# A change to a kernel

A Trainium2 kernel in raw Bass. Each change is traced through the code before it is run; then its result is given, and at the end why.

## The inputs

From the reference program:

~~~python
D_MODEL = 1024
BATCH = 1
SEQ = 256
DEPTH = 2
DEC_BATCH = 8
DEC_SEQ = 8
PAST_LEN = 1024
PAGE_SIZE = 128
N_A_LAYERS = DEPTH // 2
SSM_GROUP = 16
N_GROUPS = D_MODEL // SSM_GROUP
SSM_STATE = 64
DT_MIN = 1e-3
DT_MAX = 1e-1
N_HEADS = 16
HEAD_DIM = D_MODEL // N_HEADS
N_KV_HEADS = 4
GQA_GROUP = N_HEADS // N_KV_HEADS
CMP_BLOCK = 32
CMP_STRIDE = 16
CMP_HIDDEN = 2 * HEAD_DIM
SEL_BLOCK = 64
N_SEL = 16
WINDOW = 512
WIN_QBLOCK = 128
SEL_QBLOCK = 32
ROPE_THETA = 10000.0
D_FF = 2816
CONV_WIDTH = 3
EPS = 1e-6
NEG = -1e30
kernel_name = 'yoco_s5_nsa_convffn_step'
~~~

The reference program's inputs, by name, type and shape:

~~~text
x_prompt: float32 [1, 256, 1024]
x_sample: float32 [8, 8, 1024]
cache_nsa_paged: float32 [80, 128, 4, 4, 64]
cache_nsa_window: float32 [8, 512, 2, 4, 64]
state_ssm_re: float32 [1, 8, 64, 64]
state_ssm_im: float32 [1, 8, 64, 64]
state_ffn_conv: float32 [2, 8, 2, 5632]
page_table: int32 [8, 8]
c_prompt: float32 [1, 1024]
c_sample: float32 [8, 1024]
norm_pre: float32 [2, 2, 1024]
norm_post: float32 [2, 2, 1024]
w_mod: float32 [2, 2, 1024, 3072]
b_mod: float32 [2, 2, 3072]
ssm_lam_re: float32 [1, 64, 64]
ssm_lam_im: float32 [1, 64, 64]
ssm_log_dt: float32 [1, 64]
ssm_b_re: float32 [1, 64, 64, 16]
ssm_b_im: float32 [1, 64, 64, 16]
ssm_c_re: float32 [1, 64, 16, 64]
ssm_c_im: float32 [1, 64, 16, 64]
ssm_d: float32 [1, 1024]
w_glu: float32 [1, 1024, 1024]
b_glu: float32 [1, 1024]
ffn_w_up: float32 [2, 1024, 5632]
ffn_conv_w: float32 [2, 3, 5632]
ffn_conv_b: float32 [2, 5632]
ffn_w_down: float32 [2, 2816, 1024]
norm_kv: float32 [1024]
w_mod_kv: float32 [1024, 2048]
b_mod_kv: float32 [2048]
w_kv: float32 [1024, 1536]
cmp_pe: float32 [2, 32, 64]
cmp_w1: float32 [2, 2048, 128]
cmp_b1: float32 [2, 128]
cmp_w2: float32 [2, 128, 64]
w_qg: float32 [1, 1024, 1072]
w_o: float32 [1, 1024, 1024]
~~~

## The kernel

This version passes the check below. Parts that the changes do not touch are left out, as marked.

~~~python
from contextlib import ExitStack
import concourse.bass as bass
from concourse import mybir
P = 128
D, SEQ, DB, DS, PAST, PAGE = 1024, 256, 8, 8, 1024, 128
NH, KVH, GQA, HD = 16, 4, 4, 64
T = SEQ + DB * DS
NB = 1 + DB
KT = D // P
ST = 32
FT = 22
NPG = PAST // PAGE
WIN = 512
NC, NCP = 63, 15
# ... lines 15 to 20 left out
RING = 3
# ... lines 22 to 30 left out
VEC = [("norm_pre", 32), ("norm_post", 32), ("norm_kv", 8), ("b_mod", 112), ("ssm_d", 8), ("b_glu", 8),
# ... lines 32 to 37 stand in the diff
    AX = mybir.AxisListType.X
    ctx = ExitStack()
    with ctx:
        sems = {}
        def S(name):
            if name not in sems:
                sems[name] = ctx.enter_context(nc.semaphore(name))
            return sems[name]
        def sb(name, cols, dt=F32, rows=P):
# ... lines 47 to 58 stand in the diff
        vc = sb("vc", NB * 256)[:, :].rearrange("p (b n) -> p b n", b=NB)
        cmp_bias = sb("cmp_bias", 2)[:, :]
        eps = sb("eps", 1)[:, :]
# ... lines 62 to 68 stand in the diff
            return PS[:, i, :]
        def table(t, cols):
            out, at = {}, 0
# ... lines 72 to 75 left out
        C = table(consts, CONST)
        V = table(vec, VEC)
        ident = C["ident"]
# ... lines 79 to 83 left out
        def carver():
            at = [0]
            def carve(cols):
                v = arena[:, at[0]:at[0] + cols]
                at[0] += cols
                assert at[0] <= AR, at[0]
                return v
            return carve
        carve = carver()
# ... lines 93 to 96 left out
        HG = carve(2 * KVH * NC).rearrange("p (s h n) -> p s h n", s=2, h=KVH)
        E = carve(2 * ST * 32).rearrange("p (e s n) -> p e s n", e=2, s=ST)
# ... lines 99 to 108 stand in the diff
        decay4, t1, t2, z = unit(decay), unit(t1f), unit(t2f), unit(zf)
        VS = [unit(v) for v in VSf]
# ... lines 111 to 114 left out
        h0 = t2f[:, 0:512].rearrange("p (e s b) -> p e s b", e=2, s=ST)
# ... lines 116 to 145 stand in the diff
        rt1 = PT[:, 0:T]
# ... lines 147 to 163 left out
        stream, place = [], {}
        def add_chunk(name, loads, used_by, used_at):
            place[name] = len(stream)
            stream.append((name, loads, used_by, used_at))
        def whole(src):
            n = src.shape[-1]
            return [(lambda s, n=n: s[:, 0:n], src, None)]
        units = 2 * 8
        for j in range(6):
            add_chunk(f"mod{j}", whole(dram["w_mod"][j]), "mod_mm", j + 1)
        mod_of_unit = []
# ... lines 175 to 181 left out
        mod_bank = [5, 6, 5, 6, 5, 6] + [5] * 22
# ... lines 183 to 188 left out
        def ffn_chunks(l):
            for j in range(11):
                add_chunk(f"up{l}_{j}", whole(dram["w_up"][11 * l + j]), f"up{l}_mm", 2 * j + 2)
            for j in range(8):
                add_chunk(f"down{l}_{j}", whole(dram["w_down"][8 * l + j]), f"down{l}_mm", j + 1)
        ffn_chunks(0)
# ... lines 195 to 203 stand in the diff
            loads.append((lambda s: s[:, 2048:3072], dram["win_k"][b], None))
            add_chunk(f"k{b}", loads, "s_mm", NPJ + b + 1)
        def v_chunk(b):
            loads = [(lambda s, j=j: s[:, 256 * j:256 * j + 256], "pool_v", NPG * b + j) for j in range(NPG)]
# ... lines 208 to 217 left out
        landed = []
        slot_count = [0] * RING
        for n, (_, loads, _, _) in enumerate(stream):
            slot_count[n % RING] += 16 * len(loads)
            landed.append(slot_count[n % RING])
        def arrived(eng, name):
            n = place[name]
# ... lines 225 to 232 stand in the diff
        NV = [(5 if kind == "sample" else 3) for kind, _, _ in jobs]
        NPR = [(2 if kind == "sample" else 9) for kind, _, _ in jobs]
# ... lines 235 to 242 stand in the diff
            def page(i):
                return sp.value_load(pages[0:1, i:i + 1], min_val=0, max_val=dram["pool_v"].shape[0] - 1)
            def chunk(name):
                n = place[name]
                _, loads, _, _ = stream[n]
                if n >= RING:
                    _, _, used_by, used_at = stream[n - RING]
# ... lines 250 to 291 left out
                                 ).then_inc(S(f"xt{u % 2}_in"), 16)
# ... lines 293 to 298 stand in the diff
            for n in range(first_after, len(stream)):
                name = stream[n][0]
                chunk(name)
                if name == "kv0":
                    sp.wait_ge(S("conv_rows0"), 2 * FT)
# ... lines 304 to 310 stand in the diff
            sp.wait_ge(S("conv_rows1"), 2 * FT)
            sp.dma_start(dram["out_conv"][1], conv_rows.rearrange("p j a b r -> p (j a b r)")).then_inc(S("out_conv"), 16)
            sp.wait_ge(S("x_done3"), KT + 1)
            sp.dma_start(dram["out_y"], x).then_inc(S("out_y"), 16)
            sp.wait_ge(S("out_ssm"), 16)
            sp.wait_ge(S("out_conv"), 32)
            sp.wait_ge(S("out_kv"), 16)
# ... lines 318 to 331 stand in the diff
                    if k == 0:
# ... lines 333 to 336 left out
                mm.then_inc(S("sum"), 1)
# ... lines 338 to 368 stand in the diff
            for q in range(16):
# ... lines 370 to 386 left out
            def hidden(u):
                e = u // DB
                if u % DB == 0:
                    pe.wait_ge(S("w1_in"), 16 * (e + 1))
                    if e == 1:
                        pe.wait_ge(S("hid_ev"), u)
                    for l in range(16):
                        mm = pe.matmul(PS[:, 6, 500:501], w1[:, l, :], pe_[:, e, l:l + 1], start=(l == 0), stop=(l == 15))
                    mm.then_inc(S("pb_mm"), 1)
                    pe.wait_ge(S("pb_ev"), e + 1)
                pe.wait_ge(S(f"xt{u % 2}_in"), 16 * NPG * (u // 2 + 1))
                if u >= 1:
                    pe.wait_ge(S("hid_ev"), u)
                for l in range(16):
                    mm = pe.matmul(PS[:, 6, 0:KVH * NC], w1[:, l, :], XT[:, u % 2, :, l:l + 8 * (NC - 1) + 1:8],
                                   start=(l == 0), stop=(l == 15))
                mm.then_inc(S("hid_mm"), 1)
# ... lines 404 to 415 left out
            def outputs_of(u):
# ... lines 417 to 423 left out
                        mm = pe.matmul(PS[r:r + 32, 4, 0:T], CX[:, e, 2 * u + i, :], VS[u % 2][:, i, e, :], start=(e == 0), stop=(e == 1))
# ... lines 425 to 448 stand in the diff
                pe.matmul(PS[:, 4 + i % 2, 0:T], C["rot"], src, start=True, stop=True).then_inc(S("rope_mm"), 1)
            pe.wait_ge(S("kv_ev"), 12)
# ... lines 451 to 453 left out
            for e in range(2):
                for hd in range(KVH):
                    for par in range(2):
                        hp = hd % 2
# ... lines 458 to 466 left out
            pe.wait_ge(S("hp_ev"), 2)
# ... lines 468 to 470 left out
            mm.then_inc(S("pkc_mm"), 1)
# ... lines 472 to 507 stand in the diff
            pe.wait_ge(S("gate_ev"), 1)
# ... lines 509 to 549 left out
            def turned(j):
                kind, a, qt = jobs[j]
                sc = SC[j % 2]
                pe.wait_ge(S("p_ready"), before(NPR, j + 1))
                if kind == "prompt":
                    K = P * (qt + 1)
                    cols = [[(base + g * K + P * kt, P) for g in range(GQA)] for base in (0, 1024) for kt in range(qt + 1)]
                    cols.append([(2048 + NCP * g, NCP) for g in range(GQA)])
                    groups = [[(sc[:, c:c + n], n) for c, n in grp] for grp in cols]
# ... lines 559 to 570 stand in the diff
                    mm.then_inc(S("tr_mm"), 1)
            def values(j):
                kind, a, qt = jobs[j]
                if j >= 1:
                    pe.wait_ge(S("o_ev"), before(NOE, j))
                pe.wait_ge(S("tr_ev"), evacs_before[j + 1])
                if kind == "prompt":
                    hp = a % 2
                    out = PS[64 * hp:64 * hp + 64, 7, :]
                    ops = [(VT[:, kt, 256 * sl + HD * a:256 * sl + HD * a + HD], P) for sl in range(2) for kt in range(qt + 1)]
# ... lines 581 to 583 left out
                else:
                    vs = arrived(pe, f"v{a}")
# ... lines 586 to 592 stand in the diff
                                           start=(n == 0), stop=(n == len(ops) - 1))
                mm.then_inc(S("pv_mm"), 1)
            scores(0)
            for j in range(len(jobs)):
                if j + 1 < len(jobs):
# ... lines 598 to 605 stand in the diff
            sums(8)
        @block.scalar
        def _(act):
            def squares(r, src, ready, count):
                act.wait_ge(S(ready), count)
                act.activation(h[:, 0:4, :], src[:, 0:4, :], ACT.Square).then_inc(S("sqa"), 1)
            def root(r):
# ... lines 613 to 621 stand in the diff
                for m in range(4):
                    tile = mod_tile[j] + m
                    act.activation(mod[:, tile, :], PS[:, mod_bank[j], NB * m:NB * m + NB], ACT.Identity,
                                   bias=b_mod[:, tile:tile + 1]).then_inc(S("mod_ev"), 1)
            def tiles_out(tag, dst, n, ev, scale=1.0, banks=(0, 1, 2, 3)):
                for m in range(n):
                    act.wait_ge(S(f"{tag}_mm"), m + 1)
                    act.activation(dst[:, m, :], PS[:, banks[m % len(banks)], 0:T], ACT.Copy, scale=scale).then_inc(S(ev), 1)
            def ffn(l):
                act.wait_ge(S(f"ext_zero{l}"), 3)
                for j in range(FT):
# ... lines 633 to 639 left out
                    act.activation(e[:, :, 2:2 + SEQ], pair[:, :, 0:SEQ], ACT.Copy).then_inc(S(f"up_ev{l}"), 1)
                    act.activation(e[:, :, 2 + SEQ:].rearrange("p a (b r) -> p a b r", b=DB)[:, :, :, 2:],
                                   pair[:, :, SEQ:T].rearrange("p a (b r) -> p a b r", b=DB), ACT.Copy).then_inc(S(f"up_ev{l}"), 1)
# ... lines 643 to 663 stand in the diff
            act.activation(pr["mag"], pr["lrdt"], ACT.Exp).then_inc(S("mag"), 1)
            act.wait_ge(S("phases"), 2)
            act.activation(E[:, 1], phase_sin, ACT.Sin, scale=TWO_PI_IN).then_inc(S("trig"), 1)
            act.activation(E[:, 0], phase_cos, ACT.Sin, scale=TWO_PI_IN).then_inc(S("trig"), 1)
# ... lines 668 to 676 left out
            def hidden(u):
                e = u // DB
                if u % DB == 0:
                    act.wait_ge(S("pb_mm"), e + 1)
                    act.activation(cmp_bias[:, e:e + 1], PS[:, 6, 500:501], ACT.Identity, bias=V["cmp_b1"][:, e:e + 1]).then_inc(S("pb_ev"), 1)
                    act.wait_ge(S("pb_ev"), e + 1)
                act.wait_ge(S("hid_mm"), u + 1)
                if u >= 2:
                    act.wait_ge(S("kc_mm"), u - 1)
                act.activation(HG[:, u % 2].rearrange("p h n -> p (h n)"), PS[:, 6, 0:KVH * NC], ACT.Gelu_apprx_tanh,
                               bias=cmp_bias[:, e:e + 1]).then_inc(S("hid_ev"), 1)
# ... lines 688 to 694 left out
            def last_states(u):
                act.wait_ge(S("s_ready"), u + 1)
                v = VS[u % 2]
                act.activation(FS[:, 2 * u:2 * u + 2, :, 0], v[:, :, :, SEQ - 1], ACT.Copy).then_inc(S("last_states"), 1)
                act.activation(FS[:, 2 * u:2 * u + 2, :, 1:], v[:, :, :, SEQ + DS - 1::DS], ACT.Copy).then_inc(S("last_states"), 1)
            def gelu(f):
# ... lines 701 to 713 stand in the diff
            last_states(units - 1)
# ... lines 715 to 731 left out
            tiles_out("kv", KV, 12, "kv_ev")
            for e in range(2):
                act.wait_ge(S("pair_mm"), e + 1)
                act.activation(XP[:, KVH * e:KVH * e + KVH, :].rearrange("p h n -> p (h n)"), bank(e), ACT.Copy).then_inc(S("pair_ev"), 1)
            for e in range(2):
                act.wait_ge(S("pcmp_mm"), e + 1)
                act.activation(HP[:, e, :], PS[:, 2 + e, 0:KVH * NCP], ACT.Gelu_apprx_tanh, bias=cmp_bias[:, e:e + 1]).then_inc(S("hp_ev"), 1)
# ... lines 739 to 753 stand in the diff
                sc, s = SC[j % 2], j % 2
# ... lines 755 to 757 left out
                if kind == "prompt":
                    K = P * (qt + 1)
# ... lines 760 to 764 left out
                else:
                    for i, v in enumerate((sc[:, 0:1032], sc[:, 1032:1552])):
                        act.activation(v, v, ACT.Exp, bias=nmax[:, s, i:i + 1], accum_out=ssum[:, s, i:i + 1]).then_inc(S("exp"), 1)
                for n in range(NG[j]):
                    G = groups_before[j] + n
                    act.wait_ge(S("tr_mm"), G + 1)
# ... lines 771 to 777 stand in the diff
                        rows = NCP if kind == "prompt" and n == NG[j] - 1 else P
                        act.activation(PT[0:rows, 512 * n:512 * n + 512], PS[0:rows, bk, :], ACT.Copy).then_inc(S("tr_ev"), 1)
                act.wait_ge(S("pv_mm"), j + 1)
                if kind == "prompt":
                    hh, hp = a // 2, a % 2
# ... lines 783 to 801 left out
        def _(pool):
            pool.memset(eps, EPS).then_inc(S("eps"), 1)
            pool.memset(BX, 0.0).then_inc(S("zeroed"), 1)
# ... lines 805 to 810 stand in the diff
# ... lines 811 to 824 left out
                    pool.tensor_tensor(grid(pt1), fine(x1), coarse(x2), ALU.mult).then_inc(S("pool_chain"), 1)
                    pool.tensor_tensor(grid(pt2), fine(y1), coarse(y2), ALU.mult).then_inc(S("pool_chain"), 1)
# ... lines 827 to 877 left out
        def _(dve):
            chain, posted = [0], {}
            def link(ins):
                chain[0] += 1
                ins.then_inc(S("dve_chain"), 1)
                dve.wait_ge(S("dve_chain"), chain[0])
            def post(ins, name, own=True):
                posted[name] = posted.get(name, 0) + 1
                ins.then_inc(S(name), 1)
                if own:
                    dve.wait_ge(S(name), posted[name])
            def tt(out, a, b, op):
                return dve.tensor_tensor(out, a, b, op)
# ... lines 891 to 895 left out
            def samples(v):
                return v[:, :, SEQ:T].rearrange("p k (b t) -> p k b t", b=DB)
# ... lines 898 to 907 stand in the diff
# ... lines 908 to 915 left out
            def norm_weights(tile, pre, post_):
# ... lines 917 to 919 left out
                if post_ is not None:
                    g_ = mod[:, tile + 16:tile + 24, :]
                    link(tt(g_, g_, post_.unsqueeze(2).broadcast_to([P, KT, NB]), ALU.mult))
            def ts(out, a, s1, s2, op0, op1=None):
# ... lines 924 to 951 stand in the diff
            post(tt(pr["lrdt"], lr, pr["dt"], ALU.mult), "lrdt")
# ... lines 953 to 986 left out
            link(tt(pr["z_re"], pr["u"], pr["v"], ALU.add))
# ... lines 988 to 993 stand in the diff
# ... lines 994 to 1015 left out
            dve.wait_ge(S("x_in"), 16)
# ... lines 1017 to 1020 left out
# ... lines 1021 to 1026 stand in the diff
            def sine(s):
# ... lines 1028 to 1032 left out
            for u in range(units):
# ... lines 1034 to 1051 left out
                link(tt(v[:, :, 0, :], t1[:, :, 0, :], t2[:, :, 1, :], ALU.subtract))
# ... lines 1053 to 1072 stand in the diff
            inverse(3)
            added(3, 40, 1)
# ... lines 1075 to 1080 stand in the diff
                link(tt(dst, src, C["cos"], ALU.mult))
                post(tt(dst, dst, rt1, ALU.add), "roped")
            for i, m in enumerate((4, 5, 8, 9)):
# ... lines 1084 to 1089 stand in the diff
            dve.wait_ge(S("spread_mm"), 1)
# ... lines 1091 to 1119 left out
            for j, (kind, a, qt) in enumerate(jobs):
# ... lines 1121 to 1126 left out
                if kind == "prompt":
                    K = P * (qt + 1)
# ... lines 1129 to 1156 left out
                if kind == "prompt":
# ... lines 1158 to 1161 left out
                    for br in (1, 2):
                        for g in range(GQA):
                            i = 4 * br + g
                            post(ts(views[br][:, g, :], views[br][:, g, :], fac[:, s, i:i + 1], None, ALU.mult), "p_ready", own=False)
# ... lines 1166 to 1171 stand in the diff
            added(6, 64, 2)
# ... lines 1173 to 1178 stand in the diff
            inverse(8)
            added(8, 88, 3)
def _weight_chunks(w, group):
    K, M = w.shape
    kt, mt = K // P, M // P
# ... lines 1184 to 1193 left out
    half = HD // 2
# ... lines 1195 to 1284 left out
    up = pairs(i["ffn_w_up"])
# ... lines 1286 to 1296 left out
    conv = o["out_conv"].reshape(2, P, FT, 2, NB, 2).transpose(0, 4, 5, 3, 2, 1).reshape(2, NB, 2, 2 * FT * P)
# ... lines 1298 to 1312 left out
    dram = {n: nc.dram_tensor(n, a.shape, _mybir.dt.from_np(a.dtype), kind="ExternalInput").ap() for n, a in arrays.items()}
    for n, shape in _OUTS.items():
        dram[n] = nc.dram_tensor(n, shape, _mybir.dt.float32, kind="ExternalOutput").ap()
# ... lines 1316 to 1318 left out
~~~

## The check

Each version is built for the chip and then run in the instruction-level simulator with its race detector on. The run must end, and the outputs must be finite and agree with the reference within bounds. A version can fail by a data race, a semaphore race, a deadlock, NaN or inf, wrong values, a read of memory that it has not written, or a refusal by the build. The simulator fills memory that was never written with NaN and refuses most reads of bytes that still belong to an earlier tile.

## Change 1, to the kernel above

~~~diff
--- before.py
+++ after.py
@@ -32,6 +32,7 @@
        ("conv_w", 264), ("conv_b", 88), ("cmp_pe", 32), ("cmp_b1", 2), ("cmp_w2", 128)]
 def build_step(nc, dram):
     F32 = mybir.dt.float32
+    BF16 = mybir.dt.bfloat16
     I32 = mybir.dt.int32
     ALU = mybir.AluOpType
     ACT = mybir.ActivationFunctionType
@@ -47,12 +48,20 @@
             return ctx.enter_context(nc.sbuf_tensor(name, [rows, cols], dt))
         consts = sb("consts_sb", sum(n for _, n in CONST))
         vec = sb("vec_sb", sum(n for _, n in VEC))
-        x = sb("x_sb", KT * T)[:, :].rearrange("p (k t) -> p k t", t=T)
-        h = sb("h_sb", KT * T)[:, :].rearrange("p (k t) -> p k t", t=T)
+        x_sb, h_sb = sb("x_sb", KT * T), sb("h_sb", KT * T)
+        x = x_sb[:, :].rearrange("p (k t) -> p k t", t=T)
+        h = h_sb[:, :].rearrange("p (k t) -> p k t", t=T)
+        def parts(v, n):
+            return v.bitcast(BF16).rearrange("p (k e t) -> p k e t", k=n, e=2)
+        hb = parts(h_sb[:, :], KT)
         wk = sb("wk_sb", KT * T)[:, :].rearrange("p (k t) -> p k t", t=T)
         ring = sb("ring", RING * SLOT)[:, :].rearrange("p (s n) -> p s n", n=SLOT)
+        ring_hi = ring.rearrange("p s n -> p (s n)").bitcast(BF16).rearrange("p (s n e) -> p s n e", s=RING, e=2)[:, :, :, 1]
+        lo = sb("lo", 2 * 1024)[:, :].bitcast(BF16).rearrange("p (s n) -> p s n", s=2)
         mod = sb("mod", 112 * NB)[:, :].rearrange("p (m b) -> p m b", b=NB)
-        silc = sb("silc", KT * NB)[:, :].rearrange("p (k b) -> p k b", b=NB)
+        silc_sb = sb("silc", 2 * KT * NB)
+        silc = silc_sb[:, 0:KT * NB].rearrange("p (k b) -> p k b", b=NB)
+        silb = silc_sb[:, KT * NB:].bitcast(BF16).rearrange("p (e k b) -> p e k b", e=2, b=NB)
         rinv = sb("rinv", T)[:, :]
         rroot = sb("rroot", T)[:, :]
         kcT = sb("kcT", NB * 2 * NC)[:, :].rearrange("p (b e n) -> p b e n", b=NB, e=2)
@@ -62,7 +71,7 @@
         conv_rows = sb("conv_rows", 2 * FT * 2 * NB)[:, :].rearrange("p (j a b r) -> p j a b r", a=2, b=NB, r=2)
         pages = sb("pages", DB * NPG, I32, rows=1)
         prefix = sb("prefix_sb", 2 * FT * 2 * DB)[:, :].rearrange("p (j a b r) -> p j a b r", a=2, b=DB, r=2)
-        AR = 23400
+        AR = 20850
         arena = sb("arena", AR)
         PS = ctx.enter_context(nc.psum_tensor("PS", [P, 8, 512], F32))
         def bank(i):
@@ -99,10 +108,12 @@
         AH = carve(2 * ST * DB).rearrange("p (e s b) -> p e s b", e=2, s=ST)
         FS = carve(ST * 2 * NB).rearrange("p (s e b) -> p s e b", s=ST, e=2)
         SP_ = carve(24 * ST).rearrange("p (i s) -> p i s", s=ST)
-        TC = carve(2 * 2 * T).rearrange("p (s i t) -> p s i t", s=2, i=2)
-        TS = carve(2 * 2 * T).rearrange("p (s i t) -> p s i t", s=2, i=2)
+        TC = x_sb[:, 0:4 * T].rearrange("p (s i t) -> p s i t", s=2, i=2)
+        TS = x_sb[:, 4 * T:8 * T].rearrange("p (s i t) -> p s i t", s=2, i=2)
         decay = carve(4 * T)
-        t1f, t2f, zf = carve(4 * T), carve(4 * T), wk[:, 4:8, :].rearrange("p k t -> p (k t)")
+        t12 = carve(8 * T)
+        gb = parts(t12, KT)
+        t1f, t2f, zf = t12[:, 0:4 * T], t12[:, 4 * T:], wk[:, 4:8, :].rearrange("p k t -> p (k t)")
         VSf = [carve(4 * T), wk[:, 0:4, :].rearrange("p k t -> p (k t)")]
         def unit(v):
             return v.rearrange("p (i e t) -> p i e t", i=2, e=2)
@@ -116,30 +127,33 @@
         phase_sin = wk[:, 0:4, :].rearrange("p k t -> p (k t)")[:, 0:1024].rearrange("p (s n) -> p s n", n=32)
         phase_cos = wk[:, 4:8, :].rearrange("p k t -> p (k t)")[:, 0:1024].rearrange("p (s n) -> p s n", n=32)
         phase_tmp = t1f[:, 0:1024].rearrange("p (s n) -> p s n", n=32)
-        sig = t1f[:, 0:2 * T].rearrange("p (s t) -> p s t", s=2)
+        sig = VSf[0][:, 0:2 * T].rearrange("p (s t) -> p s t", s=2)
         lam = SP_[:, 0:2, :]
         ldt = SP_[:, 2, :]
         NP_ = ["dt", "lrdt", "th", "k", "thr", "phi", "phi_hi", "phi_lo", "mag", "a_re", "a_im", "den", "u", "v", "w", "z_re", "z_im",
                "zl_re", "zl_im", "q"]
         pr = {n: SP_[:, 3 + i, :] for i, n in enumerate(NP_)}
         carve = carver()
-        U = carve(FT * T).rearrange("p (j t) -> p j t", t=T)
+        U = parts(carve(FT * T), FT)
+        UF = carve(3 * T).rearrange("p (s t) -> p s t", s=3)
         XE = carve(3 * 2 * EXT).rearrange("p (s a t) -> p s a t", s=3, a=2)
         CV = carve(3 * 2 * CW).rearrange("p (s a t) -> p s a t", s=3, a=2)
         SG = carve(3 * CW).rearrange("p (s t) -> p s t", s=3)
         carve = carver()
         KV = carve(12 * T).rearrange("p (m t) -> p m t", t=T)
-        Qr = carve(KT * T).rearrange("p (m t) -> p m t", t=T)
+        qr_sb = carve(KT * T)
+        ob = parts(qr_sb, KT)
+        Qr = qr_sb.rearrange("p (m t) -> p m t", t=T)
         Qp = wk
         O = h
         QBr = carve(2 * DB * P).rearrange("p (e b n) -> p e b n", e=2, b=DB)
         SC1 = carve(2108)
         QBp = SC1[:, 0:2048].rearrange("p (e b n) -> p e b n", e=2, b=DB)
-        VN = carve(DB * 512).rearrange("p (b n) -> p b n", b=DB)
         VT = carve(2 * 512).rearrange("p (k n) -> p k n", k=2)
         SC0 = carve(2108)
         SC = [SC0, SC1]
         PT = carve(2560)
+        VN = PT[:, 1920:2432]
         small = carve(1390)
         XP = SC0[:, 0:1024].rearrange("p (h n) -> p h n", h=8)
         HP = SC0[:, 1024:1144].rearrange("p (s n) -> p s n", s=2)
@@ -195,9 +209,9 @@
         for j in range(3):
             add_chunk(f"kv{j}", whole(dram["w_kv"][j]), "kv_mm", 4 * j + 4)
         add_chunk("w1", [(lambda s, e=e: s[:, 2048 * e:2048 * e + 2048], dram["cmp_w1"][e], None) for e in range(2)], "pcmp_mm", 2)
+        add_chunk("gate", whole(dram["w_gate"]), "gate_mm", 3)
         for j in range(2):
             add_chunk(f"q{j}", whole(dram["w_q"][j]), "q_mm", 4 * j + 4)
-        add_chunk("gate", whole(dram["w_gate"]), "gate_mm", 3)
         def k_chunk(b):
             loads = [(lambda s, j=j: s[:, 0:2048].rearrange("p (e n) -> p e n", e=2)[:, :, PAGE * j:PAGE * j + PAGE],
                       "pool_k", NPG * b + j) for j in range(NPG)]
@@ -225,8 +239,8 @@
             eng.wait_ge(S(f"ring{n % RING}"), landed[n])
             return ring[:, n % RING, :]
         jobs = [("prompt", hd, qt) for hd in range(KVH) for qt in range(2)] + [("sample", b, 0) for b in range(DB)]
-        NG = [(4 if kind == "sample" else 3 + 2 * qt) for kind, _, qt in jobs]
-        NE = [(5 if kind == "sample" else n) for (kind, _, _), n in zip(jobs, NG)]
+        NG = [(5 if kind == "sample" else 3 + 2 * qt) for kind, _, qt in jobs]
+        NE = [(6 if kind == "sample" else n) for (kind, _, _), n in zip(jobs, NG)]
         groups_before = [sum(NG[:j]) for j in range(len(jobs) + 1)]
         evacs_before = [sum(NE[:j]) for j in range(len(jobs) + 1)]
         NX = [(2 if kind == "sample" else 12) for kind, _, _ in jobs]
@@ -235,8 +249,18 @@
         NOE = [(2 if kind == "sample" else 1) for kind, _, _ in jobs]
         def before(counts, j):
             return sum(counts[:j])
+        pieces = {}
+        for name, loads, _, _ in stream:
+            if name[0:3] in ("mod", "glu") or name[0:2] in ("up", "kv") or name[0] in "qo" or name[0:4] == "down":
+                for half in range(2):
+                    pieces[name, half] = len(pieces)
+        piece_list = list(pieces)
+        def piece_tiles(name):
+            return 11 if name[0:4] == "down" else 16
         nth_norm = {r: n + 1 for n, r in enumerate((0, 1, 2, 3, 4, 6, 7, 8))}
+        nth_split = {r: n + 1 for n, r in enumerate((2, 4, 5, 7))}
         nth_mod = {r: n + 1 for n, r in enumerate((0, 2, 4, 5, 7))}
+        down_banks = (6, 7, 0, 1)
         block = ctx.enter_context(nc.Block())
         @block.sync
         def _(sp):
@@ -293,6 +317,8 @@
             for j in range(2):
                 chunk(f"glu{j}")
             sp.dma_start(prefix, dram["prefix"][0].rearrange("p (j a b r) -> p j a b r", a=2, b=DB, r=2)).then_inc(S("prefix_in"), 16)
+            sp.wait_ge(S("s_ready"), units)
+            sp.dma_start(x, dram["x"]).then_inc(S("x_in"), 16)
             sp.wait_ge(S("last_states"), 2 * units)
             sp.dma_start(dram["out_ssm"], FS.rearrange("p s e b -> p (s e b)")).then_inc(S("out_ssm"), 16)
             first_after = place["up0_0"]
@@ -304,7 +330,7 @@
                     sp.dma_start(dram["out_conv"][0], conv_rows.rearrange("p j a b r -> p (j a b r)")).then_inc(S("out_conv"), 16)
                     sp.wait_ge(S("prefixed0"), FT)
                     sp.dma_start(prefix, dram["prefix"][1].rearrange("p (j a b r) -> p j a b r", a=2, b=DB, r=2)).then_inc(S("prefix_in"), 16)
-                if name == "q0":
+                if name == "gate":
                     sp.wait_ge(S("roped"), 4)
                     sp.wait_ge(S("kv_ev"), 12)
                     sp.dma_start(dram["out_kv"], KV).then_inc(S("out_kv"), 16)
@@ -318,14 +344,25 @@
             sp.wait_ge(S("out_y"), 16)
         @block.tensor
         def _(pe):
+            def product(out, name, tile, hi, low, start, stop):
+                n, per = place[name], piece_tiles(name)
+                p = pieces[name, tile // per]
+                if tile % per == 0:
+                    pe.wait_ge(S("lo_ready"), p + 1)
+                w = ring_hi[:, n % RING, P * tile:P * tile + P]
+                wl = lo[:, p % 2, P * (tile % per):P * (tile % per) + P]
+                mm = pe.matmul(out, wl, hi, start=start, stop=False)
+                if tile % per == per - 1:
+                    mm.then_inc(S("lo_used"), 1)
+                pe.matmul(out, w, hi, start=False, stop=False)
+                return pe.matmul(out, w, low, start=False, stop=stop)
             def modulation(j):
-                w = arrived(pe, f"mod{j}").rearrange("p (m k n) -> p m k n", m=4, k=KT)
                 if j >= 2:
                     pe.wait_ge(S("mod_ev"), 4 * (j - 1) if j < 6 else 4 * j)
                 for m in range(4):
                     for k in range(KT):
-                        mm = pe.matmul(PS[:, mod_bank[j], NB * m:NB * m + NB], w[:, m, k, :],
-                                       silc[:, k, :], start=(k == 0), stop=(k == KT - 1))
+                        mm = product(PS[:, mod_bank[j], NB * m:NB * m + NB], f"mod{j}", KT * m + k, silb[:, 0, k, :], silb[:, 1, k, :],
+                                     k == 0, k == KT - 1)
                 mm.then_inc(S("mod_mm"), 1)
             def sums(r):
                 for k in range(KT):
@@ -338,31 +375,35 @@
             def h_ready(r):
                 pe.wait_ge(S("hp"), KT * nth_mod[r])
                 pe.wait_ge(S("hs"), nth_mod[r])
-            def dense(tag, chunks, kt, rhs, per, banks, ev):
+            def dense(tag, chunks, kt, src, per, banks, ev, ready):
                 m = 0
                 for name in chunks:
-                    w = arrived(pe, name)[:, 0:per * kt * P].rearrange("p (m k n) -> p m k n", m=per, k=kt)
                     for i in range(per):
                         if m >= len(banks):
                             pe.wait_ge(S(ev), m - len(banks) + 1)
                         for k in range(kt):
-                            mm = pe.matmul(PS[:, banks[m % len(banks)], 0:T], w[:, i, k, :], rhs(k), start=(k == 0), stop=(k == kt - 1))
+                            if m == 0:
+                                pe.wait_ge(S(ready[0]), ready[1] + k + 1)
+                            mm = product(PS[:, banks[m % len(banks)], 0:T], name, kt * i + k, src[:, k, 0, :], src[:, k, 1, :],
+                                         k == 0, k == kt - 1)
                         mm.then_inc(S(f"{tag}_mm"), 1)
                         m += 1
+            def split_of(r):
+                return "h_lo", KT * (nth_split[r] - 1)
             def ffn(l):
-                h_ready((2, 7)[l])
+                ready = split_of((2, 7)[l])
                 for j in range(FT):
-                    w = arrived(pe, f"up{l}_{j // 2}").rearrange("p (m k n) -> p m k n", m=4, k=KT)
                     if j >= 3:
                         pe.wait_ge(S(f"up_ev{l}"), 2 * (j - 2))
                     for a in range(2):
                         for k in range(KT):
-                            mm = pe.matmul(PS[:, 2 * (j % 3) + a, 0:T], w[:, 2 * (j % 2) + a, k, :], h[:, k, :],
-                                           start=(k == 0), stop=(k == KT - 1))
+                            if j == 0 and a == 0:
+                                pe.wait_ge(S(ready[0]), ready[1] + k + 1)
+                            mm = product(PS[:, 2 * (j % 3) + a, 0:T], f"up{l}_{j // 2}", 16 * (j % 2) + KT * a + k,
+                                         hb[:, k, 0, :], hb[:, k, 1, :], k == 0, k == KT - 1)
                     mm.then_inc(S(f"up{l}_mm"), 1)
-                pe.wait_ge(S(f"u_done{l}"), 2 * FT)
-                dense(f"down{l}", [f"down{l}_{j}" for j in range(8)], FT, lambda k: U[:, k, :], 1, (0, 1, 2, 3), f"down{l}_ev")
-            pe.wait_ge(S("silc"), 1)
+                dense(f"down{l}", [f"down{l}_{j}" for j in range(8)], FT, U, 1, down_banks, f"down{l}_ev", (f"u_lo{l}", 0))
+            pe.wait_ge(S("silb"), 2)
             for j in range(6):
                 modulation(j)
             pe.wait_ge(S("bx_done"), 4)
@@ -425,24 +466,22 @@
                 mm.then_inc(S("y_mm"), 1)
             for u in range(units):
                 inputs_of(u)
+                hidden(u)
                 modulation(mod_of_unit[u][0])
-                hidden(u)
-                for j in mod_of_unit[u][1:]:
-                    modulation(j)
                 if u >= 1:
                     compressed(u - 1)
                     outputs_of(u - 1)
+                for j in mod_of_unit[u][1:]:
+                    modulation(j)
             compressed(units - 1)
             outputs_of(units - 1)
-            pe.wait_ge(S("g_ready"), KT)
-            dense("glu", ["glu0", "glu1"], KT, lambda k: h[:, k, :], 4, (0, 1, 2, 3), "glu_ev")
+            dense("glu", ["glu0", "glu1"], KT, gb, 4, (0, 1, 2, 3), "glu_ev", ("g_lo", 0))
             sums(1)
             sums(2)
             ffn(0)
             sums(3)
             sums(4)
-            h_ready(4)
-            dense("kv", ["kv0", "kv1", "kv2"], KT, lambda k: h[:, k, :], 4, (0, 1, 2, 3), "kv_ev")
+            dense("kv", ["kv0", "kv1", "kv2"], KT, hb, 4, (0, 1, 2, 3), "kv_ev", split_of(4))
             def rotated(i, src):
                 if i >= 2:
                     pe.wait_ge(S("rope_read"), i - 1)
@@ -472,36 +511,26 @@
             for hd in range(KVH):
                 mm = pe.matmul(PS[0:NCP, 7, HD * hd:HD * hd + HD], hp_[:, 1, hd, :], w2[:, 1, :], start=True, stop=True)
             mm.then_inc(S("pkc_mm"), 1)
-            for n in range(2 + DB):
-                bk = (0, 1, 2, 3)[n % 4]
-                if n < 4:
-                    pe.wait_ge(S("pair_ev"), 2)
-                    pe.wait_ge(S("hp_ev"), 2)
-                else:
-                    pe.wait_ge(S("vt_ev"), n - 3)
+            pe.wait_ge(S("hp_ev"), 2)
+            for n in range(2):
                 for sl in range(2):
                     for hh in range(2):
-                        src = KV[:, (6, 10)[sl] + hh, :]
                         at = 256 * sl + P * hh
-                        if n < 2:
-                            mm = pe.transpose(PS[:, bk, at:at + P], src[:, P * n:P * n + P], ident)
-                        else:
-                            c = SEQ + DS * (n - 2)
-                            mm = pe.transpose(PS[0:DS, bk, at:at + P], src[:, c:c + DS], ident)
+                        mm = pe.transpose(PS[:, n, at:at + P], KV[:, (6, 10)[sl] + hh, P * n:P * n + P], ident)
                 mm.then_inc(S("vt_mm"), 1)
             h_ready(5)
-            pe.wait_ge(S("vt_ev"), 2 + DB)
-            dense("q", ["q0", "q1"], KT, lambda k: h[:, k, :], 4, (0, 1, 2, 3), "q_ev")
             wg = arrived(pe, "gate")[:, 0:KT * 3 * NH].rearrange("p (k n) -> p k n", k=KT)
             pe.wait_ge(S("pkc_ev"), 2)
             for k in range(KT):
-                mm = pe.matmul(PS[0:3 * NH, 7, 0:DB * DS], wg[:, k, :], h[:, k, SEQ:T], start=(k == 0), stop=(k == KT - 1))
+                mm = pe.matmul(PS[0:3 * NH, 7, 0:DB * DS], wg[:, k, :], wk[:, k, SEQ:T], start=(k == 0), stop=(k == KT - 1))
             mm.then_inc(S("gate_mm"), 1)
             for qt in range(2):
                 at = 64 + 3 * NH * qt
                 for k in range(KT):
-                    mm = pe.matmul(PS[:, 7, at:at + 3 * NH], h[:, k, P * qt:P * qt + P], wg[:, k, :], start=(k == 0), stop=(k == KT - 1))
+                    mm = pe.matmul(PS[:, 7, at:at + 3 * NH], wk[:, k, P * qt:P * qt + P], wg[:, k, :], start=(k == 0), stop=(k == KT - 1))
                 mm.then_inc(S("gate_mm"), 1)
+            pe.wait_ge(S("vt_ev"), 2)
+            dense("q", ["q0", "q1"], KT, hb, 4, (0, 1, 2, 3), "q_ev", split_of(5))
             for i in range(4, 12):
                 pe.wait_ge(S("q_ev"), i - 3)
                 rotated(i, Qp[:, i - 4, :])
@@ -559,12 +588,14 @@
                 else:
                     groups = [[(sc[:, c + P * i:c + P * i + P], P) for i in range(4)] for c in (0, 512, 1032)]
                     groups.append([(sc[:, 1024:1032], DS), (sc[:, 1544:1552], DS), (PC[:, a, 0:NC], NC)])
+                    new = slice(SEQ + DS * a, SEQ + DS * a + DS)
+                    groups.append([(KV[:, m, new], DS) for m in (6, 7, 10, 11)])
                 for n, grp in enumerate(groups):
                     G = groups_before[j] + n
                     if G >= 2:
                         jj = max(i for i in range(len(jobs)) if groups_before[i] <= G - 2)
                         k = G - 2 - groups_before[jj]
-                        done = evacs_before[jj] + k + 1 + (1 if k == 3 and jobs[jj][0] == "sample" else 0)
+                        done = evacs_before[jj] + k + 1 + (1 if k >= 3 and jobs[jj][0] == "sample" else 0)
                         pe.wait_ge(S("tr_ev"), done)
                     for i, (src, rows) in enumerate(grp):
                         mm = pe.transpose(PS[0:rows, 5 + G % 2, P * i:P * i + P], src, ident)
@@ -586,7 +617,7 @@
                     for hh in range(2):
                         hc = P * hh
                         ops = [(vs[:, 256 * c + hc:256 * c + hc + P], P) for c in range(12)]
-                        ops += [(VN[0:DS, a, 256 * sl + hc:256 * sl + hc + P], DS) for sl in range(2)]
+                        ops += [(VN[0:DS, 256 * sl + hc:256 * sl + hc + P], DS) for sl in range(2)]
                         ops.append((vc[0:NC, a, hc:hc + P], NC))
                         for n, (lhs, rows) in enumerate(ops):
                             mm = pe.matmul(PS[:, 7, 64 * hh:64 * hh + 64], lhs, PT[0:rows, P * n + 64 * hh:P * n + 64 * hh + 64],
@@ -598,8 +629,7 @@
                     scores(j + 1)
                 turned(j)
                 values(j)
-            pe.wait_ge(S("o_ev"), before(NOE, len(jobs)))
-            dense("o", ["o0", "o1"], KT, lambda k: O[:, k, :], 4, (0, 1, 2, 3), "o_ev2")
+            dense("o", ["o0", "o1"], KT, ob, 4, (0, 1, 2, 3), "o_ev2", ("o_lo", 0))
             sums(6)
             sums(7)
             ffn(1)
@@ -613,9 +643,10 @@
                 act.wait_ge(S("sum"), nth_norm[r])
                 act.activation(rroot, PS[:, 7, 0:T], ACT.Sqrt, scale=1.0 / D, bias=eps).then_inc(S("root"), 1)
             def modulated(r, tile):
+                dst = h if r == 0 else wk
                 for k in range(KT):
                     act.wait_ge(S("scaled"), KT * (nth_mod[r] - 1) + k + 1)
-                    act.activation(h[:, k, 0:SEQ], h[:, k, 0:SEQ], ACT.Identity, bias=mod[:, tile + k, 0:1],
+                    act.activation(dst[:, k, 0:SEQ], dst[:, k, 0:SEQ], ACT.Identity, bias=mod[:, tile + k, 0:1],
                                    scale=mod[:, tile + 8 + k, 0:1]).then_inc(S("hp"), 1)
             def modulation(j):
                 act.wait_ge(S("mod_mm"), j + 1)
@@ -643,21 +674,30 @@
                     act.wait_ge(S(f"up_ev{l}"), 2 * j + 2)
                     act.wait_ge(S(f"prefixed{l}"), j + 1)
                     if j >= 3:
-                        act.wait_ge(S(f"u_done{l}"), 2 * (j - 2))
+                        act.wait_ge(S(f"u_mul{l}"), 2 * (j - 2))
                     for a in range(2):
                         m = 2 * j + a
                         act.activation(CV[:, s, a, :], e[:, a, 0:CW], ACT.Identity, bias=conv_b[:, l, m:m + 1],
                                        scale=conv_w[:, l, m, 0:1]).then_inc(S(f"conv0_{l}"), 1)
                     if j >= 1:
                         gate_of(l, j - 1)
+                    if j >= 2:
+                        high_of(l, j - 2)
                 gate_of(l, FT - 1)
-                tiles_out(f"down{l}", wk, KT, f"down{l}_ev")
+                high_of(l, FT - 2)
+                high_of(l, FT - 1)
+                tiles_out(f"down{l}", wk, KT, f"down{l}_ev", banks=down_banks)
+            def high_of(l, j):
+                act.wait_ge(S(f"u_mul{l}"), 2 * j + 2)
+                act.activation(U[:, j, 0, :], UF[:, j % 3, :], ACT.Copy).then_inc(S(f"u_hi{l}"), 1)
             def gate_of(l, j):
                 act.wait_ge(S(f"conv2_{l}"), 2 * j + 2)
                 act.activation(SG[:, j % 3, :], CV[:, j % 3, 1, :], ACT.Silu).then_inc(S(f"sg{l}"), 1)
             act.wait_ge(S("eps"), 1)
             act.wait_ge(S("c_in"), 16)
             act.activation(silc, silc, ACT.Silu).then_inc(S("silc"), 1)
+            act.wait_ge(S("silc"), 1)
+            act.activation(silb[:, 0], silc, ACT.Copy).then_inc(S("silb"), 1)
             act.wait_ge(S("params_in"), 64)
             act.activation(pr["dt"], ldt, ACT.Exp).then_inc(S("dt"), 1)
             act.wait_ge(S("lrdt"), 1)
@@ -701,13 +741,13 @@
                 act.wait_ge(S("y_read"), f + 1)
                 act.activation(h[:, f, :], h[:, f, :], ACT.Gelu_apprx_tanh).then_inc(S("g_ready"), 1)
             for u in range(units):
+                hidden(u)
                 modulation(mod_of_unit[u][0])
-                hidden(u)
-                for j in mod_of_unit[u][1:]:
-                    modulation(j)
                 if u >= 1:
                     compressed(u - 1)
                     last_states(u - 1)
+                for j in mod_of_unit[u][1:]:
+                    modulation(j)
                 if u >= 3 and u % 2 == 1:
                     gelu((u - 3) // 2)
             compressed(units - 1)
@@ -739,15 +779,14 @@
             act.wait_ge(S("pkc_mm"), 2)
             act.activation(kcT[:, DB, :, 0:NCP], PS[:, 6, 0:2 * NCP].rearrange("p (e n) -> p e n", e=2), ACT.Copy).then_inc(S("pkc_ev"), 1)
             act.activation(vc[0:NCP, DB, :], PS[0:NCP, 7, 0:KVH * HD], ACT.Copy).then_inc(S("pkc_ev"), 1)
-            for n in range(2 + DB):
+            for n in range(2):
                 act.wait_ge(S("vt_mm"), n + 1)
-                dst, rows = (VT[:, n, :], P) if n < 2 else (VN[0:DS, n - 2, :], DS)
-                act.activation(dst, PS[0:rows, n % 4, :], ACT.Copy).then_inc(S("vt_ev"), 1)
+                act.activation(VT[:, n, :], bank(n), ACT.Copy).then_inc(S("vt_ev"), 1)
             modulated(5, 48)
-            tiles_out("q", Qp, KT, "q_ev", scale=HD ** -0.5)
             act.wait_ge(S("gate_mm"), 3)
             act.activation(gf[0:3 * NH, :], PS[0:3 * NH, 7, 0:DB * DS], ACT.Sigmoid).then_inc(S("gate_ev"), 1)
             act.activation(gp, PS[:, 7, 64:64 + 6 * NH].rearrange("p (k n) -> p k n", k=2), ACT.Sigmoid).then_inc(S("gate_ev"), 1)
+            tiles_out("q", Qp, KT, "q_ev", scale=HD ** -0.5)
             act.wait_ge(S("c_shift"), 1)
             act.activation(PC[:, :, 0:NC], PC[:, :, 0:NC], ACT.Exp).then_inc(S("c_exp"), 1)
             for j, (kind, a, qt) in enumerate(jobs):
@@ -771,7 +810,9 @@
                     if n == 0 and j >= 1:
                         act.wait_ge(S("pv_mm"), j)
                     bk = 5 + G % 2
-                    if kind == "sample" and n == 3:
+                    if kind == "sample" and n == 4:
+                        act.activation(VN[0:DS, :], PS[0:DS, bk, :], ACT.Copy).then_inc(S("tr_ev"), 1)
+                    elif kind == "sample" and n == 3:
                         act.activation(PT[0:DS, 1536:1792], PS[0:DS, bk, 0:256], ACT.Copy).then_inc(S("tr_ev"), 1)
                         act.activation(PT[0:NC, 1792:1920], PS[0:NC, bk, 256:384], ACT.Copy).then_inc(S("tr_ev"), 1)
                     else:
@@ -805,6 +846,8 @@
             pool.memset(CX, 0.0).then_inc(S("zeroed"), 1)
             pool.wait_ge(S("trig"), 2)
             pool.wait_ge(S("mag"), 1)
+            pool.wait_ge(S("hs"), 1)
+            pool.wait_ge(S("scaled"), KT)
             run = C["scan_run"]
             n_tab = [0]
             def tab(ins):
@@ -898,10 +941,32 @@
             def per_sample(tile):
                 return mod[:, tile:tile + KT, 1:NB].unsqueeze(3).broadcast_to([P, KT, DB, DS])
             def modulated(r, tile):
+                dst = h if r == 0 else wk
+                link(tt(dst[:, :, SEQ:T], x[:, :, SEQ:T], rinv[:, SEQ:T].unsqueeze(1).broadcast_to([P, KT, DB * DS]), ALU.mult))
+                link(tt(samples(dst), samples(dst), per_sample(tile + 8), ALU.mult))
+                post(tt(samples(dst), samples(dst), per_sample(tile), ALU.add), "hs")
                 for k in range(KT):
-                    post(tt(h[:, k, :], x[:, k, :], rinv, ALU.mult), "scaled", own=(k == KT - 1))
-                link(tt(samples(h), samples(h), per_sample(tile + 8), ALU.mult))
-                post(tt(samples(h), samples(h), per_sample(tile), ALU.add), "hs")
+                    post(tt(dst[:, k, 0:SEQ], x[:, k, 0:SEQ], rinv[:, 0:SEQ], ALU.mult), "scaled", own=(k == KT - 1))
+            def split(dst, src, k, name):
+                link(dve.tensor_copy(dst[:, k, 0, :], src[:, k, :]))
+                post(tt(dst[:, k, 1, :], src[:, k, :], dst[:, k, 0, :], ALU.subtract), name, own=False)
+            def split_modulated(r):
+                for k in range(KT):
+                    dve.wait_ge(S("hp"), KT * (nth_mod[r] - 1) + k + 1)
+                    split(hb, wk, k, "h_lo")
+            made = [0]
+            def low_parts(count=1):
+                for _ in range(count):
+                    p = made[0]
+                    made[0] += 1
+                    name, half = piece_list[p]
+                    n, cols = place[name], P * piece_tiles(name)
+                    dve.wait_ge(S(f"ring{n % RING}"), landed[n])
+                    if p >= 2:
+                        dve.wait_ge(S("lo_used"), p - 1)
+                    c = cols * half
+                    post(tt(lo[:, p % 2, 0:cols], ring[:, n % RING, c:c + cols], ring_hi[:, n % RING, c:c + cols], ALU.subtract),
+                         "lo_ready", own=False)
             def added(r, tile, i):
                 for k in range(KT):
                     ins = tt(wk[:, k, :], wk[:, k, :], rinv, ALU.mult)
@@ -924,28 +989,38 @@
                 return dve.tensor_scalar(out, a, s1, s2, op0, op1) if op1 is not None else dve.tensor_scalar(out, a, s1, s2, op0)
             def ffn(l):
                 for j in range(FT):
+                    low_parts()
                     s = j % 3
                     for k in (1, 2):
                         for a in range(2):
                             m = 2 * j + a
-                            if k == 1:
-                                dve.wait_ge(S(f"conv0_{l}"), 2 * j + a + 1)
-                            else:
-                                dve.wait_ge(S(f"conv1_{l}"), 2 * j + a + 1)
+                            dve.wait_ge(S(f"conv{k - 1}_{l}"), 2 * j + a + 1)
                             post(dve.scalar_tensor_tensor(out=CV[:, s, a, :], in0=XE[:, s, a, k:k + CW], scalar=conv_w[:, l, m, k:k + 1],
                                                           in1=CV[:, s, a, :], op0=ALU.mult, op1=ALU.add), f"conv{k}_{l}", own=False)
                     if j >= 1:
-                        product(l, j - 1)
-                product(l, FT - 1)
-            def product(l, j):
+                        gated(l, j - 1)
+                    if j >= 2:
+                        low_of(l, j - 2)
+                gated(l, FT - 1)
+                low_of(l, FT - 2)
+                low_of(l, FT - 1)
+                low_parts(16 if l == 0 else 14)
+            def gated(l, j):
                 s = j % 3
                 dve.wait_ge(S(f"sg{l}"), j + 1)
-                post(tt(U[:, j, 0:SEQ], CV[:, s, 0, 0:SEQ], SG[:, s, 0:SEQ], ALU.mult), f"u_done{l}", own=False)
-                a_, g_ = CV[:, s, 0, :], SG[:, s, :]
-                o_ = U[:, j, SEQ:T]
-                post(tt(o_.rearrange("p (b t) -> p b t", b=DB), every_ten(a_), every_ten(g_), ALU.mult), f"u_done{l}", own=False)
+                if j >= 3:
+                    dve.wait_ge(S(f"u_lo{l}"), j - 2)
+                post(tt(UF[:, s, 0:SEQ], CV[:, s, 0, 0:SEQ], SG[:, s, 0:SEQ], ALU.mult), f"u_mul{l}", own=False)
+                post(tt(UF[:, s, SEQ:T].rearrange("p (b t) -> p b t", b=DB), every_ten(CV[:, s, 0, :]), every_ten(SG[:, s, :]), ALU.mult),
+                     f"u_mul{l}")
+            def low_of(l, j):
+                dve.wait_ge(S(f"u_hi{l}"), j + 1)
+                post(tt(U[:, j, 1, :], UF[:, j % 3, :], U[:, j, 0, :], ALU.subtract), f"u_lo{l}")
             def every_ten(v):
                 return v[:, CW - 10 * DB:CW].rearrange("p (b t) -> p b t", t=DS + 2)[:, :, 2:]
+            dve.wait_ge(S("silb"), 1)
+            post(tt(silb[:, 1], silc, silb[:, 0], ALU.subtract), "silb", own=False)
+            low_parts(2)
             dve.wait_ge(S("params_in"), 64)
             lr, li = lam[:, 0, :], lam[:, 1, :]
             dve.wait_ge(S("dt"), 1)
@@ -988,6 +1063,7 @@
             link(tt(pr["u"], pr["a_im"], pr["zl_re"], ALU.mult))
             link(tt(pr["v"], pr["q"], pr["zl_im"], ALU.mult))
             link(tt(pr["z_im"], pr["u"], pr["v"], ALU.subtract))
+            low_parts(10)
             dve.wait_ge(S("bc_in"), 48)
             dve.wait_ge(S("zeroed"), 2)
             m1 = phase_sin.rearrange("p s n -> p (s n)")[:, 0:512].rearrange("p (s c) -> p s c", s=ST)
@@ -1021,6 +1097,7 @@
             g_post = V["norm_post"].rearrange("p (s k) -> p s k", s=4)
             norm_weights(0, g_pre[:, 0], g_post[:, 0])
             inverse(0)
+            low_parts(2)
             modulated(0, 0)
             def cosine(s):
                 return TC[:, s].unsqueeze(2).broadcast_to([P, 2, 2, T])
@@ -1053,20 +1130,31 @@
                 post(tt(v[:, :, 1, :], t1[:, :, 1, :], t2[:, :, 0, :], ALU.add), "s_ready")
                 if u >= 2 and u % 2 == 0:
                     y_read((u - 2) // 2)
+                low_parts(2 * len(mod_of_unit[u][1:]))
+                if u + 1 < units:
+                    low_parts(2)
+            low_parts(2)
             y_read(7)
             dve.wait_ge(S("mod_ev"), 112)
             for i, tile in ((1, 24), (2, 48), (3, 72)):
                 norm_weights(tile, g_pre[:, i], g_post[:, i])
             norm_weights(96, V["norm_kv"], None)
+            for k in range(KT):
+                dve.wait_ge(S("g_ready"), k + 1)
+                split(gb, h, k, "g_lo")
             for m in range(KT):
+                if m in (2, 4, 6, 7):
+                    low_parts()
                 dve.wait_ge(S("glu_ev"), m + 1)
                 post(tt(wk[:, m, :], h[:, m, :], sig[:, m % 2, :], ALU.mult), "wk_done", own=(m == KT - 1))
             squares(1, wk)
             inverse(1)
+            dve.wait_ge(S("x_in"), 32)
             added(1, 16, 0)
             squares(2, x)
             inverse(2)
             modulated(2, 24)
+            split_modulated(2)
             ffn(0)
             dve.wait_ge(S("down0_ev"), KT)
             squares(3, wk)
@@ -1075,6 +1163,8 @@
             squares(4, x)
             inverse(4)
             modulated(4, 96)
+            split_modulated(4)
+            low_parts(4)
             def rope(i, src, dst):
                 dve.wait_ge(S("rope_mm"), i + 1)
                 post(tt(rt1, PS[:, 4 + i % 2, 0:T], C["sin"], ALU.mult), "rope_read")
@@ -1084,6 +1174,8 @@
                 rope(i, KV[:, m, :], KV[:, m, :])
             dve.wait_ge(S("kv_mm"), 12)
             modulated(5, 48)
+            split_modulated(5)
+            low_parts(4)
             for m in range(KT):
                 dve.wait_ge(S("q_ev"), m + 1)
                 rope(4 + m, Qp[:, m, :], Qr[:, m, :])
@@ -1166,6 +1258,12 @@
                 else:
                     post(ts(sc[:, 0:1032], sc[:, 0:1032], fac[:, s, 0:1], None, ALU.mult), "p_ready", own=False)
                     post(ts(sc[:, 1032:1552], sc[:, 1032:1552], fac[:, s, 1:2], None, ALU.mult), "p_ready", own=False)
+            low_parts(2)
+            dve.wait_ge(S("o_ev"), before(NOE, len(jobs)))
+            dve.wait_ge(S("pv_mm"), len(jobs))
+            for k in range(KT):
+                split(ob, O, k, "o_lo")
+            low_parts(4)
             dve.wait_ge(S("o_ev2"), KT)
             squares(6, wk)
             inverse(6)
@@ -1173,6 +1271,7 @@
             squares(7, x)
             inverse(7)
             modulated(7, 72)
+            split_modulated(7)
             ffn(1)
             dve.wait_ge(S("down1_ev"), KT)
             squares(8, wk)
~~~

### Trace

1. Hunks in order.
- BF16; `x_sb`, `h_sb`, `hb`, `ring_hi`, `lo`, `silb`: new bf16 views and one new buffer.
- `AR` 23400 to 20850. TC and TS move onto `x_sb`. `t12`/`gb` merged. `sig` moves to `VSf[0]`.
- FFN: bf16 `U` pairs and a new `UF`. Attention: `ob` on `Qr`, VN inside PT.
- The gate chunk moves ahead of q. Sample NG/NE become 5/6. Adds `pieces`, `nth_split`, `down_banks`.
- SP reloads x after `s_ready`.
- PE: `product` does three matmuls per tile; `dense` waits on `ready`; `hidden` precedes the unit's first modulation; V transposes shrink to 2; gate reads `wk`.
- ACT: `modulated` targets wk, adds `high_of`, same reorders, VN copy at n=4.
- Pool waits `hs` and `scaled`. DVE: `split`, `low_parts`, `gated`, `low_of`.

2. Shapes. `lo` is 2048 fp32 columns, so 4096 bf16, two slots of 2048; a piece is 16*128=2048, or 11*128=1408 for down. `silb` is 72 words = 144 bf16 = 2*8*9. `hb` is 2560 words = 5120 bf16 = 8*2*320. `ring_hi` takes the odd halfwords, i.e. the high half of each fp32. Both matmul operands are bf16 and the output is fp32 PSUM. Growth of `lo` (8192 B) and silc (288 B) is below the arena saving of 10200 B. The attention carve is 3840+2560+2048+2108+1024+2108+2560+1390=17638, below 20850. The scan carve loses 2560 columns against a cut of 2550, and fits if the old slack was at least 10. Part of that carve is left out.

3. Values. `wl*hi + w*hi + w*low` omits only low times low. Truncating the weight leaves about 2^-7, the activation remainder is about 2^-8, so the loss is near 2^-15 relative. Start is only on the first of the three matmuls at k=0; stop is on the third at the last k. Groups sharing a mod bank run one after another. Closed.

4. Does `low_parts` match the stream? Pieces follow stream order. Start 2 (mod0), then 10 (mod1 to mod5), then 2 (unit 0's first). Each unit makes `2 * len(mod_of_unit[u][1:])` plus 2 for the next. After the loop 2 (glu0). The glu loop makes 4: glu1 and up0_0. `ffn(0)`: 22+16=38 = 20 up, 16 down, 2 kv0. Then 4 (kv1, kv2), 4 (q), 2 (o0), 4 (o1, up1_0). `ffn(1)`: 22+14=36 = 20 up + 16 down. The totals agree exactly.

5. Can DVE block in `low_parts` on PE work that needs later DVE work? Piece p waits `lo_used >= p - 1`, so piece p-2.
- ffn j=10: piece up 12 needs up 10 used. PE tile 10 needs `up_ev` 16, evacuation of tile 7, long past. The convolution of j=10 needed that tile anyway.
- j=21: down piece 1 needs up piece 21; PE needs `up_ev` 38. Ring slot down0_0 needs up0_8, count 18. Fine.
- The trailing 16 come after `low_of(l, FT - 1)`, so PE has every `u_lo`.
- Glu m=2 needs glu0 half 0 (PE m=0,1, no evacuation needed); m=7 needs PE m=7, `glu_ev` 4, while DVE has met 7.
- Unit u: the rest pieces need the first modulation of u, after `inputs_of(u)` and `hidden(u)`. At even u, `y_read` waits for `outputs_of(u-1)`, which PE now runs before the rest modulations, and DVE makes rest pieces after `y_read`. The reorder fits this.
- Early `low_parts(10)`: PE mod2 onward needs `mod_ev` from ACT, which earlier waits `phases`. `z_re` comes before this call and needs `a_re`, hence the trig tables, hence phases. The posting line is left out.

6. Does `lo` or the ring get overwritten early? `lo_used` is on the last low-part matmul of the piece, and the Trainium skill's TensorE page states that matmuls complete in program order. PE's ring read is ordered through DVE's `landed[n]` wait and `lo_ready`. SP refills after the PE count, which follows `lo_ready`, so DVE's ring read is also done.

7. x as TC/TS. Pool now waits `hs` 1 and `scaled` 8, so all reads of x in `modulated(0, 0)` are over. ACT's squares of x precede these through the sum and rinv. SP reloads after `s_ready` 16, posted after the last table read. DVE waits `x_in` 32 before `added(1, 16, 0)`. No cycle: up0 chunks come later and glu chunks are already issued.

8. `hidden(0)` now writes bank 6 before modulation(6), whose `mod_ev` 24 wait used to cover mod5's read of bank 6. Is the cover gone? `inputs_of(0)` still comes first and consumes h. DVE forms h after `norm_weights(0, ...)`, which rewrites mod tiles 16 to 23 and so depends on all 24 evacuations. The `h_ready(0)` call and the DVE `mod_ev` wait lie in left-out lines. With those, every read of bank 6 is over. The printed lines show no contradiction; some doubt stays.

9. FFN ring of three. ACT iteration j waits `u_mul` 2(j-2), so CV and SG slot j-3 are free. `gated(j)` waits `u_lo` j-2, i.e. `low_of(j-3)`, which waited `u_hi`, so UF is free. j=3: `gated(3)` at iteration 4 needs `u_lo` 1, made at iteration 2. ACT `high_of(j-2)` needs `gated(j-2)`, done at DVE iteration j-1. Last: `gate_of(21)`, `high_of(20)`, `high_of(21)` match `gated(21)`, `low_of(20)`, `low_of(21)`. No cycle.

10. Down banks 6,7,0,1. PE m=0 waits all 22 `u_lo`, hence all up evacuations, so 0 and 1 are free. Bank 7's root read is long over. `sums(3)` writes bank 7 after squares of wk, which need the evacuations.

11. wk and h. `split_modulated` waits each `hp`; sample columns carry DVE's own `hs` wait. hb replaces h after the sums that produced rinv, and for r=5 after `kv_mm` 12. Q output overwrites wk only after `q_mm`, which follows all splits and, in PE order, the gate reads. ACT evacuates gate before q, matching PE. `ob` overwrites Qr after `pv_mm` 16. `gb` is written after the scan and `sig` after VS[0]'s last readers, which precede glu in PE and ACT order.

12. Sample job: groups 0 to 2 fill PT 0..1535, group 3 1536..1919, group 4 VN 1920..2431. Evacuations 1,1,1,2,1=6; k=3 gives 5 and k=4 gives 6. VN columns `256*sl+hc` match transposes of tiles 6,7,10,11. ACT's `pv_mm` wait at n=0 protects the previous VN.

13. `silb` has two incrementers: ACT, then DVE after waiting for 1; PE needs 2. Ordered, so no ambiguity. `x_in` 32 is met only by the second load.

14. No printed line breaks. The riskiest new access is Pool's tables on x, closed by `pool.wait_ge(S("scaled"), KT)` and `dve.wait_ge(S("x_in"), 32)`. Residual risk is bank 6 at `hidden(0)` and the left-out early ordering. The forecast is a pass.

Verdict before the run: it passes the check (chance of passing: 77 in 100).

### Result

The version passed the check.

## Why change 1 passed

A near version failed with a data race:

~~~text
RaceCondition: Single-core race (core 0)
WRITE(x_sb) without proper synchronization with prior op READ(x_sb) which is DVE instruction #76, but this WRITE is only synchronized with DVE instructions through #75.
Prior Instruction I-14929 : DVE TensorTensor wait:S[hs]>=1 out=[dt.float32@h_sb_set:[[2560, 128], [1, 256]]] in=[dt.float32@x_sb_set:[[2560, 128], [1, 256]], dt.float32@rinv_set:[[320, 128], [1, 256]]] op=AluOpType.mult  update:S[scaled]++1
[cut]
~~~

From that version to this one:

~~~diff
--- before.py
+++ after.py
@@ -261,4 +261,5 @@
         nth_split = {r: n + 1 for n, r in enumerate((2, 4, 5, 7))}
         nth_mod = {r: n + 1 for n, r in enumerate((0, 2, 4, 5, 7))}
+        down_banks = (6, 7, 0, 1)
         block = ctx.enter_context(nc.Block())
         @block.sync
@@ -402,5 +403,5 @@
                                          hb[:, k, 0, :], hb[:, k, 1, :], k == 0, k == KT - 1)
                     mm.then_inc(S(f"up{l}_mm"), 1)
-                dense(f"down{l}", [f"down{l}_{j}" for j in range(8)], FT, U, 1, (0, 1, 2, 3), f"down{l}_ev", (f"u_lo{l}", 0))
+                dense(f"down{l}", [f"down{l}_{j}" for j in range(8)], FT, U, 1, down_banks, f"down{l}_ev", (f"u_lo{l}", 0))
             pe.wait_ge(S("silb"), 2)
             for j in range(6):
@@ -686,5 +687,5 @@
                 high_of(l, FT - 2)
                 high_of(l, FT - 1)
-                tiles_out(f"down{l}", wk, KT, f"down{l}_ev")
+                tiles_out(f"down{l}", wk, KT, f"down{l}_ev", banks=down_banks)
             def high_of(l, j):
                 act.wait_ge(S(f"u_mul{l}"), 2 * j + 2)
@@ -847,4 +848,5 @@
             pool.wait_ge(S("mag"), 1)
             pool.wait_ge(S("hs"), 1)
+            pool.wait_ge(S("scaled"), KT)
             run = C["scan_run"]
             n_tab = [0]
@@ -1163,5 +1165,5 @@
             modulated(4, 96)
             split_modulated(4)
-            low_parts(6)
+            low_parts(4)
             def rope(i, src, dst):
                 dve.wait_ge(S("rope_mm"), i + 1)
@@ -1174,5 +1176,5 @@
             modulated(5, 48)
             split_modulated(5)
-            low_parts(2)
+            low_parts(4)
             for m in range(KT):
                 dve.wait_ge(S("q_ev"), m + 1)
~~~

The place that could most easily have broken is the move of `TC` and `TS` onto `x_sb`. Pool fills these tables while DVE may still be reading x for the first norm.

The same change reorders `modulated`: the sample columns are done first and post `"hs"`, and only then does the loop over k read `x[:, k, 0:SEQ]` and post `"scaled"`. So `pool.wait_ge(S("hs"), 1)` covers none of those eight prompt reads. The line that does is `pool.wait_ge(S("scaled"), KT)`.

The near version lacks that line. It also differs in the banks of the down products and in how two `low_parts` calls share their count, and neither of these touches `x_sb`. Its message names the reader: a DVE multiply from `x_sb` and `rinv` into `h_sb` that waits `S[hs]>=1` and updates `S[scaled]`, DVE instruction #76. The write is ordered only through #75. The writer's engine is not named; likely it is Pool's first table write.

In the kernel before the change, TC and TS had their own carve, so table writes could not touch x. At the far end, SP reloads x after `S("s_ready")` reaches `units`, and DVE waits `S("x_in")` at 32 before `added(1, 16, 0)`.

The rule, from code and message: a semaphore orders only what its increment follows. A chip run was not done.

The trace in hindsight. Step 7 decided it: in "Pool now waits `hs` 1 and `scaled` 8" the `scaled` wait is the needed one, though it did not say that `hs` is now posted before the prompt reads. Step 3 is false in "omits only low times low": both low parts are also rounded to bf16, which loses terms of similar size; its conclusion stands, and the pass settles it. Step 2 is false in "fits if the old slack was at least 10": the scan carve shrinks by 2560 against a cut of 2550, so a carve that the old assert held to 23400 is now at most 20840 and fits whatever the slack was. Steps 4 (chunk order of the modulations), 5 (early `low_parts(10)`) and 8 (`h_ready(0)` and the wait on `mod_ev`) rested partly on left-out lines. The pass settles the doubts over hanging and bank 6 for the simulator. The counts recomputed, among them 17638, 38, 36 and 6, hold.

To carry over. When a buffer is reused for another engine's writes, and the reading routine is reordered in the same change, check that the writer waits on a count posted by the last read or by a later compute instruction of the reading engine, not by an earlier step of that routine.
